# A change to a kernel

A Trainium2 kernel in Tile. Each change is traced through the code before it is run; then its result is given, and at the end why.

## The inputs

From the reference program:

~~~python
D_MODEL = 2048
BATCH = 1
SEQ = 256
DEPTH = 1
CHUNK = 64
NORM_EPS = 1e-6
GDN_HEADS = 8
GDN_HEAD_DIM = 128
GDN_WIDTH = GDN_HEADS * GDN_HEAD_DIM
GDN_CONV = 4
ATT_HEADS = 8
ATT_HEAD_DIM = 128
ATT_WIDTH = ATT_HEADS * ATT_HEAD_DIM
ATT_LEFT_CHUNKS = 8
BAND = (ATT_LEFT_CHUNKS + 1) * CHUNK
REL_MAX = 256
REL_SIZE = REL_MAX + CHUNK
D_FF = 5504
IN_SPLIT = (GDN_WIDTH, GDN_WIDTH, GDN_WIDTH, GDN_WIDTH, GDN_HEADS, GDN_HEADS,
            ATT_WIDTH, ATT_WIDTH, ATT_WIDTH, D_MODEL, D_MODEL)
IN_WIDTH = sum(IN_SPLIT)
kernel_name = "hybrid_gdn_chunkattn_macaron_block"
_drawn_inputs = setup_inputs
def setup_inputs(seed: int = 0) -> dict:
    key = jax.random.key(seed)
    ks = jax.random.split(key, 24)
    f32 = jnp.float32
    L = DEPTH
    nrm = lambda k, shape, fan_in: jax.random.normal(k, shape, f32) * (fan_in ** -0.5)
    gain = lambda k, shape: 1.0 + 0.02 * jax.random.normal(k, shape, f32)
    dt = jnp.exp(jax.random.uniform(ks[8], (L, GDN_HEADS), f32, math.log(1e-3), math.log(1e-1)))
    return {
        "x": jax.random.normal(ks[0], (BATCH, SEQ, D_MODEL), f32),
        "ffn1_norm": gain(ks[1], (L, D_MODEL)),
        "ffn1_w_gate": nrm(ks[2], (L, D_MODEL, D_FF), D_MODEL),
        "ffn1_w_up": nrm(ks[3], (L, D_MODEL, D_FF), D_MODEL),
        "ffn1_w_down": nrm(ks[4], (L, D_FF, D_MODEL), D_FF),
        "mix_norm": gain(ks[5], (L, D_MODEL)),
        "w_in": nrm(ks[6], (L, D_MODEL, IN_WIDTH), D_MODEL),
        "gdn_conv": nrm(ks[7], (L, GDN_CONV, 3 * GDN_WIDTH), GDN_CONV),
        "gdn_A_log": jnp.log(jax.random.uniform(ks[9], (L, GDN_HEADS), f32, 1.0, 16.0)),
        "gdn_dt_bias": dt + jnp.log(-jnp.expm1(-dt)),
        "gdn_out_norm": gain(ks[10], (L, GDN_HEAD_DIM)),
        "att_q_norm": gain(ks[11], (L, ATT_HEAD_DIM)),
        "att_k_norm": gain(ks[12], (L, ATT_HEAD_DIM)),
        "att_rel_bias": 0.1 * jax.random.normal(ks[13], (L, ATT_HEADS, REL_SIZE), f32),
        "w_branch_gdn": nrm(ks[14], (L, GDN_WIDTH, D_MODEL), GDN_WIDTH),
        "w_branch_att": nrm(ks[15], (L, ATT_WIDTH, D_MODEL), ATT_WIDTH),
        "w_out": nrm(ks[16], (L, D_MODEL, D_MODEL), D_MODEL),
        "ffn2_norm": gain(ks[17], (L, D_MODEL)),
        "ffn2_w_gate": nrm(ks[18], (L, D_MODEL, D_FF), D_MODEL),
        "ffn2_w_up": nrm(ks[19], (L, D_MODEL, D_FF), D_MODEL),
        "ffn2_w_down": nrm(ks[20], (L, D_FF, D_MODEL), D_FF),
    }
def setup_inputs(seed=0):
    import zlib
    import numpy as np
    out = dict(_drawn_inputs(seed))
    spreads = {}
    factors = {'ffn1_norm': 5.903,
     'mix_norm': 5.132,
     'gdn_out_norm': 8.0,
     'att_q_norm': 8.0,
     'att_k_norm': 8.0,
     'att_rel_bias': 29.238,
     'ffn2_norm': 22.304}
    for name, (base, spread) in spreads.items():
        noise = np.random.default_rng([zlib.crc32(name.encode()), seed]).standard_normal(out[name].shape)
        drawn = base * np.exp(spread * noise) if base else spread * noise
        out[name] = __import__('jax').numpy.asarray(drawn.astype(out[name].dtype))
    for name, factor in factors.items():
        out[name] = (out[name] * factor).astype(out[name].dtype)
    return out
~~~

## The kernel

This version passes the check below. Parts that the changes do not touch are left out, as marked.

~~~python
from collections import deque
from contextlib import ExitStack
from itertools import chain
import numpy as np
import concourse.bass as bass
import concourse.tile as tile
from concourse import mybir
from concourse._compat import with_exitstack
F32 = mybir.dt.float32
F32R = mybir.dt.float32r
AF = mybir.ActivationFunctionType
ALU = mybir.AluOpType
AX = mybir.AxisListType
P = 128
T = 256
D = 2048
KD = D // P
FF = 5504
KF = FF // P
H = 8
W = H * P
EPS = 1e-6
BIG = 1e30
NB = 22
NH = 2
FAST = (0, 2, 4)
FOUR = (0, 2, 4, 6)
DOWN = (2, 4, 6)
SECOND = (1, 3, 0, 2, 4, 5, 6, 7)
DEEP = (2, 3, 5, 6)
LAST = (1, 3)
APART = (0, 1, 2, 4, 3, 7, 5, 6)
FIRST = (1, 3, 5, 7, 0, 2, 4, 6)
QUAD = {2: (0, 0), 3: (1, 0), 4: (0, 1), 8: (1, 1)}
CHUNKS = ((0, 4), (4, 8), (8, 11))
B32 = 32
ZG = (352, 352, 336)
@with_exitstack
def block_kernel(ctx: ExitStack, tc: tile.TileContext, a: dict, out: bass.AP):
    nc = tc.nc
    PS = bass.MemoryType.PSUM
    cp = ctx.enter_context(tc.tile_pool(name="const", bufs=1))
    hp = ctx.enter_context(tc.tile_pool(name="heap", bufs=NB))
    tp = ctx.enter_context(tc.tile_pool(name="tmp", bufs=2))
    sp = ctx.enter_context(tc.tile_pool(name="small", bufs=1))
    dp = ctx.enter_context(tc.tile_pool(name="dram", bufs=1, space=bass.MemoryType.DRAM))
    accp = ctx.enter_context(tc.tile_pool(name="acc", bufs=4, space=PS))
    corep = ctx.enter_context(tc.tile_pool(name="core", bufs=4, space=PS))
    def heap(shape, dt, name):
        return hp.tile(shape, dt, tag="h", name=name)
    def half_tile(shape, dt, name):
        return hp.tile(shape, dt, tag="q", name=name, bufs=NH)
    def acc_bank(name):
        return accp.tile([P, 512], F32, tag="acc", name=name)
    def core_bank(name):
        return corep.tile([P, 512], F32, tag="core", name=name)
    def f32(ap):
        return ap.bitcast(F32)
    vec = cp.tile([P, a["vec"].shape[1]], F32, name="vec")
    nc.sync.dma_start(vec, a["vec"])
    warm = cp.tile([P, 1], F32, name="warm")
    nc.vector.memset(warm, 0.0)
    nc.scalar.activation(warm, warm, AF.Square)
    xT = [heap([P, 8, T], F32, f"xT{b}") for b in range(2)]
    xd = [[dp.tile([P, 512], F32, name=f"xd{d}{t}") for t in range(2)] for d in range(4)]
    def load_x(k, n):
        nc.sync.dma_start(xT[k // 8][:, k % 8 : k % 8 + n, :], a["x"][:, k : k + n, :])
    zero = tp.tile([P, 512], mybir.dt.bfloat16, name="zero", tag="w", bufs=8)
    nc.vector.memset(zero, 0.0)
    idle_bank = core_bank("idle")
    for i in range(10):
        nc.tensor.matmul(idle_bank, zero[:, :P], zero, start=True, stop=True)
    cst = cp.tile([P, 6, P], F32, name="cst")
    ident, upper, lower, m_lo, m_up, ones = (cst[:, i, :] for i in range(6))
    hd = cp.tile([P, 2, H], F32, name="hd")
    vcol = lambda i: vec[:, i : i + 1]
    V_N = (0, KD, 2 * KD)
    V_CONV = 3 * KD
    V_QN, V_KN, V_ON = (V_CONV + 96 + i for i in range(3))
    def rsqrt(dst, v, n, nm):
        s = tp.tile([P, 32], F32, name=f"rs_s{nm}", tag="su", bufs=4)[:, :n]
        r = tp.tile([P, 32], F32, name=f"rs_r{nm}", tag="su", bufs=4)[:, :n]
        nc.scalar.activation(s, v, AF.Sqrt)
        nc.vector.reciprocal(r, s)
        nc.vector.tensor_mul(s, r, r)
        nc.vector.tensor_mul(s, s, v)
        nc.vector.tensor_scalar(s, s, -0.5, 1.5, op0=ALU.mult, op1=ALU.add)
        nc.vector.tensor_mul(dst, r, s)
    later = deque()
    def after(n, fn):
        later.append([n, fn])
    def tick():
        for job in later:
            job[0] -= 1
        while later and later[0][0] <= 0:
            later.popleft()[1]()
    def flush():
        while later:
            later.popleft()[1]()
    def split_to(hi, lo, src):
        nc.scalar.copy(hi, src)
        nc.vector.tensor_sub(lo, src, f32(hi))
    def turn(src, n, name):
        for c0 in range(0, n, 2):
            ps = core_bank(f"{name}_{c0}")
            m = min(2, n - c0)
            for c in range(m):
                for t in range(2):
                    nc.tensor.transpose(
                        ps[:, c * T + t * P : c * T + (t + 1) * P], src(t)[:, (c0 + c) * P : (c0 + c + 1) * P], ident
                    )
            yield c0, m, ps[:, : m * T].rearrange("p (c t) -> p c t", c=m)
    def act_sums(a, s):
        a0, a1, b0, b1 = a
        nc.vector.tensor_add(s[:, 0], a1, b1)
        nc.vector.tensor_sub(s[:, 1], s[:, 0], a0)
        nc.vector.tensor_sub(s[:, 2], a0, a1)
        nc.vector.tensor_sub(s[:, 3], b0, s[:, 1])
    class Xr:
        def __init__(self, nm, wi, fast=()):
            self.nm, self.wi, self.fast = nm, wi, fast
            self.blk, self.half = {}, None
            self.acc = sp.tile([P, 2, 4], F32, name=f"ssq{nm}", tag="ssq", bufs=2)
            self.rn = sp.tile([P, 2], F32, name=f"rn{nm}", tag="rn", bufs=2)
            self.half_rn = sp.tile([P, 2], F32, name=f"rh{nm}", tag="rh", bufs=2)
        def place(self, j):
            if j in self.fast:
                self.blk[j] = heap([P, 2, 8, P], F32R, f"xf{self.nm}_{j}")
            elif self.half is None:
                self.half = heap([P, 2, 2, 4, P], F32R, f"xr{self.nm}_{j}")
                self.blk[j] = self.half[:, 0]
            else:
                self.blk[j], self.half = self.half[:, 1], None
            return self.blk[j]
        def w(self, j, i):
            return vcol(V_N[self.wi] + 2 * j + i)
        def plain(self, j, src):
            b = self.place(j)
            for i in range(2):
                hi, lo = (b[:, s, 2 * i : 2 * i + 2, :].rearrange("p t x -> p (t x)") for s in range(2))
                nc.scalar.activation(hi, src(i), AF.Copy, scale=self.w(j, i))
                nc.vector.scalar_tensor_tensor(lo, src(i), self.w(j, i), f32(hi), op0=ALU.mult, op1=ALU.subtract)
        def scale(self, j, src, a):
            for i in range(2):
                nc.scalar.activation(
                    a[:, 2 * i : 2 * i + 2, :].rearrange("p t x -> p (t x)"), src(i), AF.Copy, scale=self.w(j, i)
                )
        def more(self, j, src, blocks=slice(4, 8)):
            a, s = (wide(f"x{x}{self.nm}{j}").rearrange("p (b x) -> p b x", x=P) for x in "as")
            self.scale(j, src, a)
            act_sums([a[:, b] for b in range(4)], s)
            for b, v in ((0, a), (4, s)):
                if b >= blocks.start:
                    split_to(self.blk[j][:, 0, b : b + 4], self.blk[j][:, 1, b : b + 4], v)
        def add(self, j, src):
            if j in self.fast:
                self.place(j)
                self.more(j, src, slice(0, 8))
            else:
                self.plain(j, src)
        def turn(self, g, xs):
            for c0, m, ps in turn(lambda t: xs[t], 4, f"xt{self.nm}{g}"):
                self.add(2 * g + c0 // 2, lambda i: ps[:, i, :])
        def square(self, g, xs):
            for t in range(2):
                sq = wide(f"sq{self.nm}_{g}{t}")
                nc.scalar.activation(sq, xs[t], AF.Square, accum_out=self.acc[:, t, g : g + 1])
        def finish(self):
            v = sp.tile([P, 2], F32, name=f"nv{self.nm}", tag="nv", bufs=2)
            nc.vector.reduce_sum(v, self.acc, axis=AX.X)
            nc.vector.tensor_scalar(v, v, 1.0 / D, EPS, op0=ALU.mult, op1=ALU.add)
            rsqrt(self.rn, v, 2, f"n{self.nm}")
            if self.fast:
                nc.vector.tensor_scalar_mul(self.half_rn, self.rn, 0.5)
                nc.scalar.activation(warm, self.rn[:, 0:1], AF.Silu)
        def sums_of(self, j, i):
            return [self.blk[j][:, s, i] for s in range(2)]
        def more_again(self, pairs):
            sums = {}
            for i, j in enumerate(pairs):
                if i % 2 == 0:
                    tile = heap([P, 2, 2, 4, P], F32R, f"xm{self.nm}{j}_{taken[0]}")
                sums[j] = tile[:, i % 2]
            def make(j):
                a, s = (wide(f"m{x}{self.nm}{j}").rearrange("p (b x) -> p b x", x=P) for x in "as")
                nc.vector.tensor_add(a, f32(self.blk[j][:, 0]), f32(self.blk[j][:, 1]))
                act_sums([a[:, b] for b in range(4)], s)
                split_to(sums[j][:, 0], sums[j][:, 1], s)
            for i, j in enumerate(pairs):
                after(2 + 2 * i, lambda j=j: make(j))
            return lambda j, b: self.sums_of(j, b) if b < 4 else [sums[j][:, s, b - 4] for s in range(2)]
        def st(self, k, t):
            return self.sums_of(k // 2, 2 * (k % 2) + t)
    def quads(blk):
        return lambda k, t: [blk[k // 4][:, k % 4, s, t * P : (t + 1) * P] for s in range(2)]
    def t_pieces(src, c0, nt, k0, k1, order=None):
        for k in order or range(k0, k1, 2):
            e = min(k + 2, k1)
            yield src[c0 : c0 + nt, :, k * P : e * P].rearrange("c p x -> p c x"), nt, e - k
    def n_pieces(src, n, kt):
        per = 1024 // n
        for k in range(0, kt, per):
            e = min(k + per, kt)
            yield src[:, k * n : e * n], n, e - k
    FG = [(c, min(4, KF - c)) for c in range(0, KF, 4)]
    def fast_pairs(f, i):
        if f == "1" and i == 0:
            return ()
        return FOUR if i + (f == "1") and any(a0 <= i < a0 + 2 for a0, _ in CHUNKS) else FAST
    def pairs_of(f, i):
        return range(KD // 2) if i else FIRST if f == "1" else SECOND
    def down_pairs(a0, a1):
        return DEEP if a1 < len(FG) else LAST
    def plan():
        for f in "12":
            for a0, a1 in CHUNKS:
                for i in range(a0, a1):
                    c, m = FG[i]
                    js = pairs_of(f, i)
                    gu = zip(*(t_pieces(a[w + f], c, m, 0, KD, [2 * j for j in js]) for w in ("wg", "wu")))
                    for j, p in zip(js, gu):
                        yield j in fast_pairs(f, i), p
                k0, k1 = FG[a0][0], sum(FG[a1 - 1])
                cols = lambda d, js=None: t_pieces(a["wd" + f], 4 * d, 4, k0, k1, js and [k0 + 2 * j for j in js])
                for d in (0, 2):
                    if a1 < len(FG):
                        js = range(KD // 2) if d else APART
                        yield from sevens(cols(d, js), cols(d + 1, js), DEEP, js)
                    elif d == 0:
                        yield from sevens(cols(0), cols(1), LAST, range(6))
                    else:
                        yield from twos(cols(2))
                        yield from twos(cols(3))
            if f == "2":
                return
            yield from mixing()
    def twos(pieces):
        for p in pieces:
            yield False, (p, next(pieces))
    def sevens(one, two, fast=DOWN, pairs=range(KD // 2)):
        for j, pieces in zip(pairs, zip(one, two)):
            yield j in fast, pieces
    def mixing():
        c0 = 0
        for n in ZG:
            yield from twos(n_pieces(a["wv"][:, c0 * KD : (c0 + n) * KD], n, KD))
            c0 += n
        heads = [n_pieces(a["wa"][g], 512, KD) for g in range(6)]
        yield from sevens(*heads[0:2])
        yield from sevens(*heads[2:4])
        conv = [t_pieces(a["wc"], c, 4, 0, KD) for c in range(0, 24, 4)]
        yield from sevens(*conv[0:2])
        for p in conv[2:]:
            yield from twos(p)
        for d in range(4):
            yield from twos(t_pieces(a["wbr"], KD + 4 * d, 4, 0, H))
        gates = [t_pieces(a["wgt"], c, 4, 0, KD) for c in range(0, 32, 4)]
        for p in gates[4:7] + heads[4:] + gates[7:]:
            yield from twos(p)
        yield from sevens(*gates[0:2])
        yield from sevens(*gates[2:4])
        for d in range(4):
            yield from twos(t_pieces(a["wbr"], 4 * d, 4, 0, H))
        for d in (0, 2):
            yield from sevens(*(t_pieces(a["wo"], 4 * (d + i), 4, 0, KD) for i in range(2)))
    weights = enumerate(plan())
    loaded, ready = deque(), deque()
    PREP, LOAD = 5, 2
    def by_k(w, k):
        return w.rearrange("p (c k x) -> p c k x", k=2, x=P)[:, :, k, :]
    def load():
        i, (fast, pieces) = next(weights, (None, (None, None)))
        if pieces is None:
            return
        raw = heap([P, 2, 1024], F32, f"raw{i}")
        for at, (src, n, kk) in enumerate(pieces):
            if i == at == 1:
                load_x(2 * FIRST[1], 2)
            if i == 0:
                for k in range(kk):
                    nc.sync.dma_start(by_k(raw[:, at], k), src[:, :, k * P : (k + 1) * P])
            elif len(src.shape) == 3:
                nc.sync.dma_start(raw[:, at, : n * kk * P].rearrange("p (c x) -> p c x", c=n), src)
            else:
                nc.sync.dma_start(raw[:, at, : n * kk], src)
        loaded.append((i, fast, pieces, raw))
    def begin():
        while len(loaded) < 1 + LOAD and len(loaded) < left[0]:
            load()
        left[0] -= 1
        i, fast, pieces, raw = loaded.popleft()
        if not fast:
            out = []
            ms = [n * kk * (P if len(src.shape) == 3 else 1) for src, n, kk in pieces]
            cuts = [(slice(0, 2), ms[0])] if ms[0] == ms[1] else [(slice(at, at + 1), m) for at, m in enumerate(ms)]
            hl = [heap([P, 2, 1024], F32R, f"w{x}{i}") for x in "hl"]
            if i < 3:
                cuts = [(slice(at, at + 1), m) for at, m in enumerate(ms)]
            todo = [tuple(w[:, at, :m] for w in (*hl, raw)) for at, m in cuts]
            if i == 0:
                todo = [tuple(by_k(w[:, at], k) for w in (*hl, raw)) for at in range(2) for k in range(2)]
            for hi, _, src in todo:
                nc.scalar.copy(hi, src)
            for at, (src, n, kk) in enumerate(pieces):
                if len(src.shape) == 3:
                    n *= P
                    cols = [w[:, at, : ms[at]].rearrange("p (c k x) -> p c k x", k=kk, x=P) for w in hl]
                    cols = [[w[:, :, j, :] for j in range(kk)] for w in cols]
                else:
                    cols = [[w[:, at, j * n : (j + 1) * n] for j in range(kk)] for w in hl]
                out.append((1, (*cols, n)))
            begun.append((todo, out))
            return
        tiled = len(pieces[0][0].shape) == 3
        n = pieces[0][1] * (P if tiled else 1)
        s = heap([P, 4, n], F32, f"s{i}")
        w1 = heap([P, 2, 2 * n], F32R, f"w{i}")
        w2 = half_tile([P, 2, n], F32R, f"v{i}")
        def by_row(w):
            if tiled:
                return w.rearrange("p b (c k x) -> p b k c x", k=2, x=P)
            return w.rearrange("p b (k n) -> p b k n", k=2)
        col = lambda w: w.rearrange("p (c x) -> p c x", x=P) if tiled else w
        R = by_row(raw[:, :, : 2 * n])
        S = s.rearrange("p b (c x) -> p b c x", x=P) if tiled else s
# ... lines 326 to 342 left out
    def prepare():
        if not begun or (taken[0] and left[0]):
            begin()
        if len(begun) == 1 and taken[0] and left[0]:
            begin()
        todo, out = begun.popleft()
        for hi, lo, src in todo:
            nc.vector.tensor_sub(lo, src, f32(hi))
        ready.extend(out)
    left = [sum(1 for _ in plan())]
    def take_weights():
        tick()
        while sum(c for c, _ in ready) <= min(PREP, taken[0]) and (left[0] or begun):
            prepare()
        taken[0] += 1
        return ready.popleft()[1]
    def run(gen):
        for _ in gen:
            pass
    def weave(core, fill):
        for n in core:
            for _ in range(n):
                next(fill, None)
    def product(dst, act, wt, start, stop):
        (ah, al), (wh, wl) = act, wt
        dst = dst[:, : int(np.prod(wh.shape[1:]))]
        if len(wh.shape) == 3:
            dst = dst.rearrange("p (c x) -> p c x", x=P)
        nc.tensor.matmul(dst, ah, wh, start=start, stop=False)
        nc.tensor.matmul(dst, ah, wl, start=False, stop=False)
        nc.tensor.matmul(dst, al, wh, start=False, stop=stop)
    def gemm(pss, kt, st, n):
        run(gemm_steps(pss, kt, st, n))
    def gemm_steps(pss, kt, st, n):
        k = 0
        while k < kt:
            wh, wl, m = take_weights()
            assert m == n, (m, n)
            for w in zip(wh, wl):
                for t in range(2):
                    product(pss[t], st(k, t), w, k == 0, k == kt - 1)
                k += 1
            if k < kt:
                yield
    def pair(name):
        return [acc_bank(f"{name}{t}") for t in range(2)]
    def wide(name, n=512):
        return tp.tile([P, 512], F32, name=name, tag="w", bufs=8)[:, :n]
    def seven(nm, n, fast, act, jobs=(), feed=None, pairs=range(KD // 2), out=None, base=None, kt=KD):
        size = {b: len(fast) for b in range(1, 9)}
        for b in (2, 3, 4, 8):
            size[b] += kt - 2 * len(fast)
        size[8] -= len(fast)
        done = dict.fromkeys(size, 0)
        banks = {}
        def add(b, act, wt):
            if b not in banks:
                banks[b] = (acc_bank if b < 5 else core_bank)(f"p{nm}_{b}")[:, :n]
            done[b] += 1
            product(banks[b], act, wt, done[b] == 1, done[b] == size[b])
        ev = {}
        idle = 0
        for at_pair, j in enumerate(pairs):
            if j in fast:
                ps = take_weights()
                for at, (b, i7, w) in enumerate(ps):
                    add(b, act(j, i7), w)
                    if at == 3:
                        tick()
            else:
                for s in range(2):
                    wh, wl, _ = take_weights()
                    if feed and s == 0:
                        feed(at_pair)
                    for k, w in enumerate(zip(wh, wl)):
                        for t in range(2):
                            add((2, 4, 3, 8)[2 * s + t], act(j, 2 * k + t), w)
                    idle += 1
                    if idle > 3 and jobs and j > max(fast, default=-1):
                        jobs.popleft()()
                    while at_pair == KD // 2 - 1 and s == 1 and jobs:
                        jobs.popleft()()
            if fast and j == fast[-1]:
                idle = 1
                g0, u0, g1, u1 = (wide(f"e{nm}_{x}", n) for x in range(4))
                nc.scalar.copy(g0, banks[1])
                nc.vector.tensor_add(u0, banks[6], g0)
                nc.vector.tensor_add(g1, banks[7], u0)
                nc.vector.tensor_add(u1, banks[5], g1)
                nc.vector.tensor_add(u0, banks[5], u0)
                ev = {2: g0, 3: u0, 4: g1, 8: u1}
                if base:
                    for b, x in base.items():
                        nc.vector.tensor_add(ev[b], x, ev[b])
        if out:
            for b, put in out.items():
                put(ev[b])
                e = wide(f"e{nm}_{b}", n)
                nc.scalar.copy(e, banks[b])
                put(e)
            return None
        if not fast:
            return banks
        for b in (2, 3, 4, 8):
            nc.vector.tensor_add(ev[b], banks[b], ev[b])
        return ev
    def gate_up(nm, f, i, xr, jobs, feed):
        c, m = FG[i]
        n, fast = m * P, fast_pairs(f, i)
        src = seven(f"f{nm}_{c}", n, fast, xr.sums_of, jobs, feed, pairs_of(f, i))
        if not fast:
            banks = src
            src = {b: wide(f"e{nm}_{c}_{b}", n) for b in QUAD}
            for b in QUAD:
                (nc.scalar.copy if b % 4 else nc.vector.tensor_copy)(src[b], banks[b])
        gs = [src[b] for b in (2, 4)]
        us = [src[b] for b in (3, 8)]
        for t in range(2):
            nc.scalar.activation(gs[t], src[(2, 4)[t]], AF.Silu, scale=xr.rn[:, t : t + 1])
        for t in range(2):
            nc.vector.scalar_tensor_tensor(
                us[t], src[(3, 8)[t]], xr.half_rn[:, t : t + 1], gs[t], op0=ALU.mult, op1=ALU.mult
            )
        return us
    def bank_sums(ps, more, nm):
        s = wide(f"s{nm}").rearrange("p (b x) -> p b x", x=P)
        b = ps.rearrange("p c (t x) -> p (c t) x", x=P)
        nc.scalar.copy(s[:, 2], b[:, 1])
        act_sums([b[:, 0], s[:, 2], b[:, 2], b[:, 3]], s)
        split_to(more[:, 0], more[:, 1], s)
    def residual(d, nm):
        xs = heap([P, 4, 512], F32, f"res{nm}_{d}")
        base = {}
        for i, (b, (dd, t)) in enumerate(QUAD.items()):
            nc.sync.dma_start(xs[:, i], xd[d + dd][t])
            base[b] = xs[:, i]
        return base
    def by_group(ev):
        return [[ev[b] for b, (g, _) in QUAD.items() if g == dd] for dd in range(2)]
    def ffn(nm, xr, nxt, feed):
        f = "1" if nxt else "2"
        jobs = deque()
        def hidden(hb, us, m, c0, more):
            for c, mm, ps in turn(lambda t: us[t][:, c0 * P :], min(2, m - c0), f"{hb.name}_{c0}"):
                dst = hb[:, c0 : c0 + mm]
                split_to(dst[:, :, 0, :], dst[:, :, 1, :], ps)
                if more is not None:
                    bank_sums(ps, more, f"{hb.name}_{c0}")
        for a0, a1 in CHUNKS:
            hid, fast, sums, half = [], down_pairs(a0, a1), {}, None
            for i in range(a0, a1):
                m = FG[i][1]
                us = gate_up(nm, f, i, xr, jobs, feed if i == 0 else None)
                hb = heap([P, 4, 2, T], F32R, f"hid{nm}_{i}")
                hid.append(hb)
                for c0 in range(0, m, 2):
                    j = 2 * (i - a0) + c0 // 2
                    if j in fast:
                        half = heap([P, 2, 2, 4, P], F32R, f"hs{nm}_{i}{j}") if half is None else half
                        sums[j], half = (half[:, 0], half) if len(sums) % 2 == 0 else (half[:, 1], None)
                    jobs.append(lambda hb=hb, us=us, m=m, c0=c0, s=sums.get(j): hidden(hb, us, m, c0, s))
            n = 3
            while jobs:
                after(n, jobs.popleft())
                n += 1
            last = a1 == len(FG)
            act = quads(hid)
            block = lambda j, b: act(2 * j + b // 2, b % 2) if b < 4 else [sums[j][:, s, b - 4] for s in range(2)]
            kt = sum(FG[a1 - 1]) - FG[a0][0]
            for d in (0,) if last else (0, 2):
                out = {
                    b: lambda e, dst=xd[d + dd][t]: nc.gpsimd.dma_start(dst, e, accum_op=ALU.add)
                    for b, (dd, t) in QUAD.items()
                }
                js = range(6) if last else range(KD // 2) if d else APART
                seven(f"d{nm}_{a0}{d}", 512, fast, block, pairs=js, out=out, kt=kt)
            if not last:
                continue
            def again(d):
                xs = fetch(d, f"{nm}{a0}")
                if nxt:
                    nxt.square(d, xs)
                    after(3, lambda: nxt.turn(d, xs))
                else:
                    after(3, lambda: store(d, xs))
            for d in range(2):
                after(3 + d, lambda d=d: again(d))
            for d in range(2, 4):
                pd = pair(f"pd{nm}_{a0}{d}")
                xs = fetch(d, f"{nm}{a0}")
                gemm(pd, sum(FG[a1 - 1]) - FG[a0][0], act, 512)
                for t in range(2):
                    nc.vector.tensor_add(xs[t], xs[t], pd[t])
                if not last:
                    put(xs, d)
                elif nxt:
                    norm(nxt, d, xs)
                elif d < 3:
                    after(3, lambda d=d, xs=xs: store(d, xs))
                else:
                    store(d, xs)
    def fetch(d, nm):
        xs = [wide(f"x{nm}_{d}{t}") for t in range(2)]
        for t in range(2):
            nc.sync.dma_start(xs[t], xd[d][t])
        return xs
    def put(xs, d):
        for t in range(2):
            nc.sync.dma_start(xd[d][t], xs[t])
    def norm(nxt, d, xs):
        put(xs, d)
        nxt.square(d, xs)
        after(3, lambda: nxt.turn(d, xs))
    def store(d, xs):
        for c0, m, ps in turn(lambda t: xs[t], 4, f"yt{d}"):
            y = wide(f"y{d}{c0}").rearrange("p (c t) -> p c t", c=m)
            if c0:
                nc.vector.tensor_copy(y, ps)
            else:
                nc.scalar.copy(y, ps)
            nc.sync.dma_start(out[:, 4 * d + c0 : 4 * d + c0 + m, :], y)
    def attention_project(xr, ab):
        nat = {nm: heap([P, 2, H, P], F32, f"att_{nm}") for nm in "qkv"}
        flat = nat["v"].rearrange("p t h d -> p t (h d)")
        c0 = 0
        for g, n in enumerate(ZG):
            pss = pair(f"pav{g}")
            gemm(pss, KD, xr.st, n)
            if g == 0:
                xr.finish()
            if g == 1:
                act = xr.more_again(DOWN)
            m = min(n, W - c0)
            for t in range(2):
# ... lines 577 to 583 left out
        for nm in "qk":
            ev = seven(f"a{nm}", 512, DOWN, act)
            for b, (g, t) in QUAD.items():
                nc.scalar.activation(
                    nat[nm][:, t, 4 * g : 4 * g + 4, :], ev[b].rearrange("p (h d) -> p h d", h=4),
                    AF.Copy, scale=xr.rn[:, t : t + 1],
                )
        return nat, act
    def attention(nat, ob):
        bias = heap([P, 2, H, P], F32, "att_bias")
        nc.sync.dma_start(bias, a["bias"])
        nc.vector.memset(bias[0:64, 0, :, 64:128], -BIG)
        ss = sp.tile([P, 2, 2, H], F32, name="att_ss")
        for i, nm in enumerate("qk"):
            sqb = heap([P, 2, H, P], F32, f"asq{nm}")
            for t in range(2):
                sq = sqb[:, t]
                nc.scalar.activation(sq, nat[nm][:, t], AF.Square)
                nc.vector.reduce_sum(ss[:, i, t, :], sq, axis=AX.X)
                yield 1
        v = sp.tile([P, 2, 2, H], F32, name="att_v")
        nc.vector.tensor_scalar(v, ss, 1.0 / P, EPS, op0=ALU.mult, op1=ALU.add)
        r = sp.tile([P, 2, 2, H], F32, name="att_r")
# ... lines 607 to 609 left out
        qk = sp.tile([P, 1], F32, name="att_qk")
        nc.vector.tensor_mul(qk, vcol(V_QN), vcol(V_KN))
        tr = {}
        yield 2
        for i, nm in enumerate("qk"):
            for t in range(2):
                nc.vector.tensor_mul(
# ... lines 617 to 620 left out
            for t in range(2):
                for g in range(2):
                    ps = core_bank(f"atr{nm}{t}{g}")
                    for j in range(4):
                        nc.tensor.transpose(ps[:, j * P : (j + 1) * P], nat[nm][:, t, 4 * g + j, :], ident)
# ... lines 626 to 636 left out
        def scores(i, t, h0):
            hn, nk = 4 // (t + 1), (t + 1) * P
            psv = core_bank(f"as{i}").rearrange("p (h k) -> p h k", h=hn)
            for j in range(hn):
                nc.tensor.matmul(
# ... lines 642 to 647 left out
            mx = sp.tile([P, hn], F32, name=f"mx{i}", tag="mx", bufs=3)
            nc.vector.tensor_reduce(mx, s, axis=AX.X, op=ALU.max, negate=True)
            den = sp.tile([P, hn], F32, name=f"den{i}", tag="den", bufs=3)
            for j in range(hn):
                nc.scalar.activation(s[:, j, :], s[:, j, :], AF.Exp, bias=mx[:, j : j + 1], accum_out=den[:, j : j + 1])
            dens[i] = den
        def turn(i, t, h0):
            hn, den = 4 // (t + 1), dens[i]
            s = scr[:, i % 2].rearrange("p (h k) -> p h k", h=hn)
            nc.vector.reciprocal(den, den)
            for j in range(hn):
                nc.vector.tensor_scalar_mul(s[:, j, :], s[:, j, :], den[:, j : j + 1])
            pt = core_bank(f"apt{i}")
            for j in range(4):
                nc.tensor.transpose(pt[:, j * P : (j + 1) * P], scr[:, i % 2, j * P : (j + 1) * P], ident)
            nc.scalar.copy(scr[:, 2 + i % 2], pt)
        def values(i, t, h0):
            hn = 4 // (t + 1)
            pT = scr[:, 2 + i % 2].rearrange("p (h a k) -> p h a k", h=hn, k=P)
            po = core_bank(f"ao{i}")
            for j in range(hn):
                for b in range(t + 1):
                    nc.tensor.matmul(
                        po[:, j * P : (j + 1) * P], vn[:, b, h0 + j, :], pT[:, j, b, :], start=(b == 0), stop=(b == t)
                    )
            dst = ob[h0 // 4][:, h0 % 4 : h0 % 4 + hn, :, t * P : (t + 1) * P]
            split_to(dst[:, :, 0, :], dst[:, :, 1, :], po[:, 0 : hn * P].rearrange("p (h k) -> p h k", h=hn))
        n = len(groups)
        for i in range(n + 2):
            for lag, stage in enumerate((scores, turn, values)):
                if 0 <= i - lag < n:
                    stage(i - lag, *groups[i - lag])
            yield 2
    def gdn_project(xr, blk, act):
        def convolve(i, hh, s):
            b = blk["qkv"[i]]
            for c0, m, ps in turn(lambda t: s[t], 4, f"ct{i}{hh}"):
                for c in range(m):
                    h = 4 * hh + c0 + c
# ... lines 687 to 694 left out
            nc.scalar.activation(y, y, AF.Silu)
        for i, nm in enumerate("qkv"):
            blk[nm] = heap([P, H, T], F32, f"gdn_{nm}")
            if i == 0:
                ev = seven("c0", 512, DOWN, act)
                for hh, s in enumerate(by_group(ev)):
                    for t in range(2):
                        nc.scalar.activation(s[t], s[t], AF.Copy, scale=xr.rn[:, t : t + 1])
                    after(3, lambda hh=hh, s=s: convolve(0, hh, s))
                yield
                continue
            for hh in range(2):
                pss = pair(f"pc{i}{hh}")
                yield from gemm_steps(pss, KD, xr.st, 512)
                s = [wide(f"c{i}{hh}{t}") for t in range(2)]
                for t in range(2):
                    nc.scalar.activation(s[t], pss[t], AF.Copy, scale=xr.rn[:, t : t + 1])
                after(3, lambda i=i, hh=hh, s=s: convolve(i, hh, s))
                yield
    def small(nm):
        return sp.tile([P, 2, H], F32, name=f"gs_{nm}")
    def gdn_decay(ab, dec):
# ... lines 717 to 733 left out
        al = sp.tile([P, H], F32, name="gs_al")
# ... lines 735 to 741 left out
        nc.vector.reciprocal(beta, beta)
        pG = core_bank("pG")
        for t in range(2):
            nc.tensor.matmul(pG[:, t * H : (t + 1) * H], upper, g[:, t], start=True, stop=True)
        nc.tensor.matmul(pG[:, 2 * H : 3 * H], lower, g[:, 0], start=True, stop=True)
        G = small("G")
        nc.vector.tensor_copy(G.rearrange("p t h -> p (t h)"), pG[:, 0 : 2 * H])
        eL = sp.tile([P, H], F32, name="gs_eL")
# ... lines 750 to 752 left out
        yield 2
        pT = core_bank("pGT")
        nc.tensor.transpose(pT[0:16, 0:P], G.rearrange("p t h -> p (t h)"), ident)
        GT = sp.tile([16, P], F32, name="gdn_GT")
        nc.vector.tensor_copy(GT, pT[0:16, 0:P])
        gd = dp.tile([16, P], F32, name="gdn_G")
        nc.sync.dma_start(gd, GT)
        dec.update(beta=beta, G=G, eG=eG, eL=eL, gd=gd)
    def gdn_core(blk, dec, res):
        QT, KT, VT = blk["q"], blk["k"], blk["v"]
        beta, G, eG, eL, gd = (dec[n] for n in ("beta", "G", "eG", "eL", "gd"))
        Gb = heap([P, 2, H, P], F32, "gdn_Gb")
        nc.sync.dma_start(Gb.rearrange("p t h j -> p (t h) j"), gd.partition_broadcast(P))
        yield 1
        ss = sp.tile([P, 2, 2, H], F32, name="gdn_ss")
        kd = half_tile([P, H, P], F32, "gdn_kd")
        sqb = heap([P, 4, 4, P], F32, "gdn_sq")
        for i, src in enumerate((KT, QT)):
            for t in range(2):
                for hh in range(2):
                    ps = core_bank(f"psq{i}{t}{hh}")
                    for j in range(4):
                        nc.tensor.transpose(ps[:, j * P : (j + 1) * P], src[:, 4 * hh + j, t * P : (t + 1) * P], ident)
                    if i == 0 and t == 0:
                        for j in range(4):
                            h = 4 * hh + j
                            nc.scalar.activation(kd[:, h], ps[:, j * P : (j + 1) * P], AF.Copy, scale=eL[:, h : h + 1])
                    sq = sqb[:, 2 * t + hh]
                    nc.scalar.activation(sq, ps.rearrange("p (h d) -> p h d", h=4), AF.Square)
                    nc.vector.reduce_sum(ss[:, i, t, 4 * hh : 4 * hh + 4], sq, axis=AX.X)
                    yield (t + hh) % 2
        qe = small("qe")
# ... lines 785 to 812 left out
        Xl = ls[:, 0].rearrange("p (c i) -> p c i", i=B32)
        nc.sync.dma_start(Xl, a["xid"])
        halves = lambda n: [(slice(b, b + n), slice(b + n, b + 2 * n)) for b in range(0, P, 2 * n)]
        strips = [slice(b, b + B32) for b in range(0, P, B32)]
        for t in range(2):
            for hh in range(2):
                ps = core_bank(f"pkk{t}{hh}")
                for j in range(4):
                    h = 4 * hh + j
# ... lines 822 to 829 left out
        A = units(E1)
        Dp = lw[:, 0].rearrange("p (j a u) -> p j a u", a=2, u=2 * H)
        L = lw[:, 1].rearrange("p (j i) -> p j i", i=B32)
# ... lines 833 to 840 left out
        tiles = (slice(0, H), slice(H, 2 * H))
        pk = {}
        def packed(n):
            pk[n] = heap([P, 2, H, P], F32, f"gdn_pk{n}")
            nc.gpsimd.memset(pk[n], 0.0)
            for lo, hi in halves(n):
                nc.gpsimd.tensor_copy(pk[n][hi, 0, :, lo], A[hi, tiles[0], lo])
                nc.gpsimd.tensor_copy(pk[n][lo, 0, :, hi], A[hi, tiles[1], lo])
# ... lines 849 to 863 left out
        yield 2
        def block(b, us):
            return ls[b, 1].rearrange("p (c a u) -> p u a c", a=2, u=2 * H)[:, us]
        R = ls[:, 2].rearrange("p (u c) -> p u c", c=64)
        Q = ls[:, 3].rearrange("p (u c) -> p u c", c=64)
# ... lines 869 to 914 left out
        S = QT[:, :, 0:P]
# ... lines 916 to 971 left out
    def z_project(xr, res):
        z = heap([P, 2, H, P], F32, "gdn_z")
        for g in range(2):
            pss = pair(f"pz{g}")
            yield from gemm_steps(pss, KD, xr.st, 512)
            for t in range(2):
                nc.scalar.activation(
                    z[:, t, 4 * g : 4 * g + 4, :], pss[t].rearrange("p (h d) -> p h d", h=4),
                    AF.Silu, scale=xr.rn[:, t : t + 1],
                )
            yield
        res.append(z)
# ... lines 984 to 1003 left out
        xs = [wide(f"xs{k4}{t}") for t in range(2)]
# ... lines 1005 to 1019 left out
    xr1.plain(FIRST[0], pair_of_x(FIRST[0]))
    def feed(s):
        if s < 7:
            xr1.plain(FIRST[s + 1], pair_of_x(FIRST[s + 1]))
        if s < 6:
            load_x(2 * FIRST[s + 2], 2)
        if s == 1:
            nc.sync.dma_start(cst, a["cst"])
        if s == 6:
            nc.sync.dma_start(hd, a["hd"].partition_broadcast(P))
        if s > 1 and FIRST[s] in xr1.fast:
            xr1.more(FIRST[s], pair_of_x(FIRST[s]))
        for k4 in range(4):
            if s == max(3, *(FIRST.index(2 * k4 + i) for i in range(2))):
                stand(k4)
        if s == 7:
            xr1.finish()
# ... lines 1037 to 1039 left out
    ab = sp.tile([P, 2, 2, H], F32, name="gdn_ab")
# ... lines 1041 to 1049 left out
    def branch_att():
        G1.extend(heap([P, D], F32, f"gate1{t}") for t in range(2))
        for d in range(4):
            pss = pair(f"pwb{d}")
            yield from gemm_steps(pss, H, quads(ob), 512)
            for t in range(2):
                nc.scalar.copy(G1[t][:, 512 * d : 512 * (d + 1)], pss[t])
            yield
    def gate_att(ds):
        for d in ds:
            pss = pair(f"pg1{d}")
            yield from gemm_steps(pss, KD, xr2.st, 512)
            for t in range(2):
                cs = slice(512 * d, 512 * (d + 1))
                s = wide(f"gt{d}{t}")
                nc.scalar.activation(s, pss[t], AF.Sigmoid, scale=xr2.rn[:, t : t + 1])
                nc.vector.tensor_mul(G1[t][:, cs], G1[t][:, cs], s)
            yield
    def gate_gdn(act):
        G0.extend(heap([P, D], F32, f"gate0{t}") for t in range(2))
        for d in (0, 2):
            ev = seven(f"g0{d}", 512, DOWN, act)
            for b, (dd, t) in QUAD.items():
                nc.scalar.activation(
                    G0[t][:, 512 * (d + dd) : 512 * (d + dd + 1)], ev[b], AF.Sigmoid, scale=xr2.rn[:, t : t + 1]
                )
# ... lines 1076 to 1084 left out
    def merged(d):
        mg.append(heap([P, 4, 2, T], F32R, f"mg{d}"))
        for c0, m, ps in turn(lambda t: G1[t][:, 512 * d : 512 * (d + 1)], 4, f"mt{d}"):
            dst = mg[d][:, c0 : c0 + m]
            split_to(dst[:, :, 0, :], dst[:, :, 1, :], ps)
            j = 2 * d + c0 // 2
            if j in DOWN:
                bank_sums(ps, ms[j], f"mg{j}")
# ... lines 1093 to 1102 left out
        after(2, lambda d=d: merged(d))
    xr3 = Xr("3", 2, FOUR)
    mq = quads(mg)
    block = lambda j, b: mq(2 * j + b // 2, b % 2) if b < 4 else [ms[j][:, s, b - 4] for s in range(2)]
    for d in (0, 2):
        ev = seven(f"wo{d}", 512, DOWN, block, base=residual(d, "wo"))
        for dd, xs in enumerate(by_group(ev)):
            norm(xr3, d + dd, xs)
    ffn("3", xr3, None, lambda s: s == 5 and xr3.finish())
_ORDER = ["x", "vec", "cst", "xid", "hd", "bias", "wg1", "wu1", "wd1", "wa", "wv", "wc", "wgt", "wbr", "wo", "wg2", "wu2", "wd2"]
def _tiles_t(w):
    k, c = w.shape
    return np.ascontiguousarray(
        w.reshape(k // P, P, c // P, P).transpose(2, 1, 0, 3).reshape(c // P, P, k)
    )
def _tiles_n(w, n):
    k, c = w.shape
    return np.ascontiguousarray(
        w.reshape(k // P, P, c // n, n).transpose(2, 1, 0, 3).reshape(c // n, P, (k // P) * n)
    )
# ... lines 1123 to 1138 left out
    cols = lambda v: v.reshape(-1, P).T
# ... lines 1140 to 1166 left out
def kernel(**inputs):
# ... lines 1168 to 1172 left out
    for name in _ORDER:
        args[name] = nc.dram_tensor(name, m[name].shape, mybir.dt.from_np(m[name].dtype), kind="ExternalInput").ap()
    out = nc.dram_tensor("y", (P, KD, T), F32, kind="ExternalOutput").ap()
# ... lines 1176 to 1181 left out
~~~

## The check

Each version is built for the chip and then run in the instruction-level simulator with its race detector on. The run must end, and the outputs must be finite and agree with the reference within bounds. A version can fail by a data race, a semaphore race, a deadlock, NaN or inf, wrong values, a read of memory that it has not written, or a refusal by the build. The simulator fills memory that was never written with NaN and refuses most reads of bytes that still belong to an earlier tile. Tile gives a tile its slot at its first write; tiles of one tag take their slots in the order in which the code first writes them, while other ready work may be reordered; a deadlock over slots is found when the kernel is built.

## Change 1, to the kernel above

~~~diff
--- before.py
+++ after.py
@@ -28,7 +28,8 @@
 DOWN = (2, 4, 6)
 SECOND = (1, 3, 0, 2, 4, 5, 6, 7)
 DEEP = (2, 3, 5, 6)
-LAST = (1, 3)
+LAST = {"1": (1, 3), "2": (1, 3, 4)}
+TAIL = {"1": ((0, 1, 2, 3, 4, 5), (0, 1, 5, 3, 4, 2)), "2": ((0, 1, 3, 5, 4, 2), (0, 1, 5, 3, 4, 2))}
 APART = (0, 1, 2, 4, 3, 7, 5, 6)
 FIRST = (1, 3, 5, 7, 0, 2, 4, 6)
 QUAD = {2: (0, 0), 3: (1, 0), 4: (0, 1), 8: (1, 1)}
@@ -209,8 +210,12 @@
         return FOUR if i + (f == "1") and any(a0 <= i < a0 + 2 for a0, _ in CHUNKS) else FAST
     def pairs_of(f, i):
         return range(KD // 2) if i else FIRST if f == "1" else SECOND
-    def down_pairs(a0, a1):
-        return DEEP if a1 < len(FG) else LAST
+    def down_pairs(f, a1):
+        return DEEP if a1 < len(FG) else LAST[f]
+    def down_order(f, a1, d):
+        if a1 == len(FG):
+            return TAIL[f][d // 2]
+        return range(KD // 2) if d else APART
     def plan():
         for f in "12":
             for a0, a1 in CHUNKS:
@@ -223,14 +228,8 @@
                 k0, k1 = FG[a0][0], sum(FG[a1 - 1])
                 cols = lambda d, js=None: t_pieces(a["wd" + f], 4 * d, 4, k0, k1, js and [k0 + 2 * j for j in js])
                 for d in (0, 2):
-                    if a1 < len(FG):
-                        js = range(KD // 2) if d else APART
-                        yield from sevens(cols(d, js), cols(d + 1, js), DEEP, js)
-                    elif d == 0:
-                        yield from sevens(cols(0), cols(1), LAST, range(6))
-                    else:
-                        yield from twos(cols(2))
-                        yield from twos(cols(3))
+                    js = down_order(f, a1, d)
+                    yield from sevens(cols(d, js), cols(d + 1, js), down_pairs(f, a1), js)
             if f == "2":
                 return
             yield from mixing()
@@ -388,7 +387,7 @@
         return [acc_bank(f"{name}{t}") for t in range(2)]
     def wide(name, n=512):
         return tp.tile([P, 512], F32, name=name, tag="w", bufs=8)[:, :n]
-    def seven(nm, n, fast, act, jobs=(), feed=None, pairs=range(KD // 2), out=None, base=None, kt=KD):
+    def seven(nm, n, fast, act, jobs=(), feed=None, pairs=range(KD // 2), out=None, base=None, kt=KD, early=None):
         size = {b: len(fast) for b in range(1, 9)}
         for b in (2, 3, 4, 8):
             size[b] += kt - 2 * len(fast)
@@ -415,8 +414,13 @@
                     if feed and s == 0:
                         feed(at_pair)
                     for k, w in enumerate(zip(wh, wl)):
+                        if early and at_pair == len(pairs) - 1 and s == k == 1:
+                            early([ev[2], ev[4]])
                         for t in range(2):
                             add((2, 4, 3, 8)[2 * s + t], act(j, 2 * k + t), w)
+                    if early and at_pair == len(pairs) - 1 and s == 0:
+                        for b in (2, 4):
+                            nc.vector.tensor_add(ev[b], banks[b], ev[b])
                     idle += 1
                     if idle > 3 and jobs and j > max(fast, default=-1):
                         jobs.popleft()()
@@ -443,7 +447,7 @@
             return None
         if not fast:
             return banks
-        for b in (2, 3, 4, 8):
+        for b in (3, 8) if early else (2, 3, 4, 8):
             nc.vector.tensor_add(ev[b], banks[b], ev[b])
         return ev
     def gate_up(nm, f, i, xr, jobs, feed):
@@ -489,7 +493,7 @@
                 if more is not None:
                     bank_sums(ps, more, f"{hb.name}_{c0}")
         for a0, a1 in CHUNKS:
-            hid, fast, sums, half = [], down_pairs(a0, a1), {}, None
+            hid, fast, sums, half = [], down_pairs(f, a1), {}, None
             for i in range(a0, a1):
                 m = FG[i][1]
                 us = gate_up(nm, f, i, xr, jobs, feed if i == 0 else None)
@@ -514,8 +518,7 @@
                     b: lambda e, dst=xd[d + dd][t]: nc.gpsimd.dma_start(dst, e, accum_op=ALU.add)
                     for b, (dd, t) in QUAD.items()
                 }
-                js = range(6) if last else range(KD // 2) if d else APART
-                seven(f"d{nm}_{a0}{d}", 512, fast, block, pairs=js, out=out, kt=kt)
+                seven(f"d{nm}_{a0}{d}", 512, fast, block, pairs=down_order(f, a1, d), out=out, kt=kt)
             if not last:
                 continue
             def again(d):
@@ -527,20 +530,12 @@
                     after(3, lambda: store(d, xs))
             for d in range(2):
                 after(3 + d, lambda d=d: again(d))
-            for d in range(2, 4):
-                pd = pair(f"pd{nm}_{a0}{d}")
-                xs = fetch(d, f"{nm}{a0}")
-                gemm(pd, sum(FG[a1 - 1]) - FG[a0][0], act, 512)
-                for t in range(2):
-                    nc.vector.tensor_add(xs[t], xs[t], pd[t])
-                if not last:
-                    put(xs, d)
-                elif nxt:
-                    norm(nxt, d, xs)
-                elif d < 3:
-                    after(3, lambda d=d, xs=xs: store(d, xs))
-                else:
-                    store(d, xs)
+            done = (lambda d, xs: norm(nxt, d, xs)) if nxt else store
+            ev = seven(
+                f"d{nm}_{a0}2", 512, fast, block, pairs=down_order(f, a1, 2), base=residual(2, f"d{nm}"), kt=kt,
+                early=lambda xs: done(2, xs),
+            )
+            done(3, [ev[3], ev[8]])
     def fetch(d, nm):
         xs = [wide(f"x{nm}_{d}{t}") for t in range(2)]
         for t in range(2):
~~~

### Trace

1. The diff, hunk by hunk.
 - `LAST` becomes per ffn: "1" gives (1, 3), "2" gives (1, 3, 4). `TAIL` gives pair orders for d = 0 and d = 2.
 - `down_pairs` takes `f`, and `down_order` is new.
 - `plan` replaces `twos(cols(2))`, `twos(cols(3))` by one `sevens` stream.
 - `seven` gains `early`: it adds banks 2 and 4 to `ev` after s = 0 of the last pair, calls `early` at s = k = 1, and at the end adds only 3 and 8.
 - `ffn` uses the new helpers. The last chunk's d = 2, 3 move from acc-bank `gemm`s to one `seven` with `residual(2, ...)` in tag "h". It touches tags acc, core, w, h and q.

2. Do plan and consumer agree? The last chunk has groups at 32, 36 and 40 with m = 4, 4, 3, so kt = 11 and the pairs are 0 to 5, pair 5 holding only k = 42. Both sides call `down_order(f, a1, d)` and `down_pairs(f, a1)`. Pair 5 is never fast, so no fast transform meets a single k. The streams agree.

3. Do the start and stop counts close? For f = "1", `size` of banks 2, 3 and 4 is 2 + 11 - 4 = 9, and bank 8 has 7. The seven plain k and two fast pairs give 9 and 7. For f = "2", banks 2, 3 and 4 have 3 + 11 - 6 = 8 and bank 8 has 5; five plain k and three fast pairs give 8 and 5. The combining block runs at `j == fast[-1]`, which is 3 or 4, and in every `TAIL` order that is the last fast pair. Closed.

4. Is `early` right on values? The last pair is 2 in both d = 2 orders. It is plain and has two k, so `s == k == 1` occurs once. Its s = 0 products go to banks 2 and 4 only and are their last. `QUAD` puts 2 and 4 in group 0 with t = 0, 1, so `done(2, ...)` gets d = 2, and [ev[3], ev[8]] is d = 3. Nothing writes ev[2] or ev[4] afterwards. The addition to `residual` is included once through `base`.

5. Does DRAM traffic order? `residual(2, ...)` reads xd[2], xd[3] after the accumulating DMAs of earlier chunks, and in the first ffn `put` later rewrites them. The Trainium skill's DMA page says that one queue does not order a read after a write and that the completion semaphore must be waited on. These are tracked tiles, `xd` from `dp.tile`, so the waits are generated. Each operand is fp32 and no GpSimd operand lies in PSUM.

6. Jobs waiting when the new `seven` begins are `after(3 + d, lambda d=d: again(d))` for d = 0, 1. Ticks by hand, order (0, 1, 5, 3, 4, 2):
 - Pair 0, plain: ticks 1 and 2.
 - Pair 1, fast: tick 3 at the take runs `again(0)`, which queues a job with count 3. Tick 4, at `at == 3`, runs `again(1)`.
 - Pair 5, plain: tick 5, then tick 6, which runs the job of d = 0.
 - Pair 3, fast: tick 7 runs the job of d = 1; tick 8.
 - Pair 4: ticks 9 and 10. Pair 2: the last two.
 The jobs at ticks 6 and 7 call `turn`, which takes `core_bank`.

7. Which core slots are free at tick 6? Tag "core" has four. `seven` opens `(acc_bank if b < 5 else core_bank)`: bank 8 at pair 0 s = 1, and 5, 6 and 7 at pair 1. All four are held. Banks 5, 6 and 7 are read only in the combining block after the last fast pair; bank 8 is read at the very end. In the old text these jobs ran beside `gemm(pd, ...)`, which held acc banks only. So the transposes must wait for the combining block, which is later in the code. Can it run first?

8. f = "1": the job is `nxt.turn`, provided xr2 is plain (its construction is left out). The combining block follows pair 3. Pair 3's weights were prepared by the take at tick 5: `ready` must exceed 5 there, and pair 5 supplies 2, so pair 3 was already prepared before the heap tiles of `place` at tick 6. Products into banks already held need no slot and may be moved ahead. The tag "w" tiles live then are four `xs` and g0, u0, g1, u1, which is 8 of 8. `plain` writes no tag "w" tile before g0. Banks 5, 6 and 7 can thus be read and freed, and the turns follow. It escapes narrowly.

9. Turns for d = 2 and 3 in f = "1" come due at the third tick of the next stage, where k = 4, 5 is taken; blocks 4 to 7 are needed from k = 8. No missing key, provided `attention_project` comes next.

10. f = "2": the jobs are `store(0, xs)` and `store(1, xs)`. `store` writes
 `y = wide(f"y{d}{c0}")`, with `nc.scalar.copy(y, ps)` or `nc.vector.tensor_copy(y, ps)`, and `y` has tag "w". Does this y precede g0 in the code? Yes: ticks 6 and 7 fall before pair 3's products, while g0, u0, g1, u1 are made after pair 4, since `fast[-1]` is 4.

11. Following the chain: g0's first write is behind y00's in tag "w", because tiles of one tag are first written in code order. y00 copies `ps`, a core tile. That core tile needs a slot, held by 5, 6, 7 and 8. Bank 6 is read only by `nc.vector.tensor_add(u0, banks[6], g0)`, bank 7 by an add that needs u0, and bank 5 by adds that need g1 or u0. All need g0. Bank 8 is read by `nc.vector.tensor_add(ev[b], banks[b], ev[b])`, with ev[8] = u1, also behind g0. Does reordering ready work help? None of these is ready, and even with pairs 3 and 4 fully multiplied no reader can run. The cycle is closed and does not depend on timing.

12. Could an earlier release help? The previous `seven` has finished with its core banks, but pair 0 and pair 1 of this one take all four again before tick 6. The omitted part of `begin` cannot change this: a fast pair touches 5, 6 and 7 by the `size` table, and pair 1 is complete before pair 5.

13. Other places: the d = 0 call in f = "2" runs `hidden` at ticks 3 and 4 as before. Pair 4's sums are made at tick 3, when only bank 8 is held in core, and pair 4 comes later in the order. Extra heap tiles include one residual and one more `hs`, beside three `hid` tiles and no live xr: these are small against 22.

14. Weighing: values, counts and DRAM order hold, and the f = "1" tail gets through. The f = "2" tail has a slot cycle between tags "core" and "w" on every schedule, which the build should find while allocating slots. The forecast is a deadlock.

Verdict before the run: it deadlocks (chance of passing: 9 in 100).

### Result

The version deadlocked.

~~~text
DeadlockException: Deadlock detected!
Tile yt0_0_16308 (needed by I-16309, InstMatmult from kernel.py::110) is waiting for a slot of tag 'core' of pool 'core' (bufs=4); all of that tag's slots are held by pd3_82_5_16281, pd3_82_6_16266, pd3_82_7_16270, pd3_82_8_16245.
If the tiles on a line above must be live at the same time, raise bufs= for their tag or give some of them another tag.
  line 1171, in kernel: with tile.TileContext(nc) as tc:
~~~

## Trying a fix

Step 11 found this fault: `yt0_0` is the transpose tile of `store(0, xs)`, due at tick 6, and `pd3_82_5` to `pd3_82_8` hold all four `core` slots. The two stores must come after g0 to u1 in the code: ticks 11 and 12.

~~~diff
--- before.py
+++ after.py
@@ -528,5 +528,5 @@
                     after(3, lambda: nxt.turn(d, xs))
                 else:
-                    after(3, lambda: store(d, xs))
+                    after(8, lambda: store(d, xs))
             for d in range(2):
                 after(3 + d, lambda d=d: again(d))
~~~

Ticks 3 and 4 plus 8 give 11 and 12, the last two, so both stores run after the combining block frees banks 5, 6 and 7. Tag "w" is then full: four `xs`, four `ev`. `yt0_0` and `yt0_2` fit the three free core slots, so their transposes release two `xs` before `y00` needs one. The risks are a miscounted tick, which would lose a store, and a fault hidden behind this one. Passing is likely. Chance of passing: 88 in 100.

The patched version passed the check.

The patched version passed the check; it was not run on a chip. The patch cures the fault for the check: it moves the two stores behind the combining block and keeps the rest of the change. "must come after g0 to u1" is too strong, since a y in a tag where no tile that the readers of the held banks need stands behind it in code order would also break the cycle. What it gives up is the stores' early place, at ticks 6 and 7. Count 8 uses the last two of twelve ticks, so a shorter order needs a new count.

## Why change 1 failed

The rule that decides the case is the stated one for Tile: tiles of one tag are first written in code order, while other ready work may be reordered. It puts g0 behind y in tag "w". The readers of the core banks need g0, directly or through u0 and g1, and y copies a transpose tile that gets no slot until one of those banks has been read. Before the change the stores ran beside a `gemm` on "acc" banks, whose results were added straight into `xs`. The "core" slots were free and no g0 stood behind y.

On a chip. The build stops while the instructions are being ordered, so no program exists and nothing reaches a chip.

On a chip. The build stops while the instructions are being ordered, so no program exists and nothing reaches a chip.

The trace in hindsight. The forecast was right. Step 11 decided it, resting on the ticks of step 6 and the four held banks of step 7. Those steps hold, and so do the counts of step 3. The result bears out step 12's claim that the omitted part of `begin` changes nothing. The patched version passed with the first ffn's jobs still at ticks 6 and 7, which agrees with step 8, though that step assumes that xr2 is plain, its construction being left out. Step 9 assumes that `attention_project` comes next. Step 13's heap estimate is not a sum, but the pass shows that the slots suffice. The values and DRAM order of steps 3 to 5 were not run in the failing version; the patched version ran them and passed.

To carry over. When a deferred job comes to run beside a routine that holds every slot of a PSUM tag, check whether the job needs a slot of that tag and fills from it a tile of a second tag. If that tile stands ahead, in code order, of a tile of the same second tag that every reader of the held banks needs, the two tags close a cycle.
